# A change to a kernel

A Trainium2 kernel in Tile. Each change is traced through the code before it is run; then its result is given, and at the end why.

## The inputs

From the reference program:

~~~python
D_MODEL = 1024
BATCH = 1
SEQ = 1024
DEPTH = 1
HEAD_DIM = 64
N_ATTN_HEADS = 8
N_KV_GROUPS = 2
HEADS_PER_GROUP = N_ATTN_HEADS // N_KV_GROUPS
ATTN_WIDTH = N_ATTN_HEADS * HEAD_DIM
CONV_WIDTH = D_MODEL - ATTN_WIDTH
KV_WIDTH = N_KV_GROUPS * HEAD_DIM
N_BRANCH = 3
CMP_BLOCK = 32
CMP_STRIDE = 16
CMP_HIDDEN = 4 * HEAD_DIM
SEL_BLOCK = 64
SEL_TOPK = 16
WINDOW = 512
Q_BLOCK = 128
CONV_K = 3
D_FF = 4 * D_MODEL
IN_WIDTH = ATTN_WIDTH + 6 * KV_WIDTH + N_BRANCH * N_ATTN_HEADS + 3 * CONV_WIDTH
EPS = 1e-6
NEG = -1e30
FORCE_BONUS = 1e4
kernel_name = "nsa_shortconv_hymba_trunk"
_drawn_inputs = setup_inputs
def setup_inputs(seed: int = 0) -> dict:
    key = jax.random.key(seed)
    ks = jax.random.split(key, 16)
    f32 = jnp.float32
    def nrm(k, shape, scale):
        return jax.random.normal(k, shape, f32) * scale
    return {
        'x': nrm(ks[0], (BATCH, SEQ, D_MODEL), 1.0),
        'g_mix_norm': 1.0 + nrm(ks[1], (DEPTH, D_MODEL), 0.02),
        'w_in': nrm(ks[2], (DEPTH, D_MODEL, IN_WIDTH), D_MODEL ** -0.5),
        'g_q': 1.0 + nrm(ks[3], (DEPTH, HEAD_DIM), 0.02),
        'g_k': 1.0 + nrm(ks[4], (DEPTH, N_BRANCH, HEAD_DIM), 0.02),
        'pe_cmp': nrm(ks[5], (DEPTH, 2, CMP_BLOCK, HEAD_DIM), 0.1),
        'w_cmp1': nrm(ks[6], (DEPTH, 2, CMP_BLOCK * HEAD_DIM, CMP_HIDDEN), (CMP_BLOCK * HEAD_DIM) ** -0.5),
        'b_cmp1': nrm(ks[7], (DEPTH, 2, CMP_HIDDEN), 0.01),
        'w_cmp2': nrm(ks[8], (DEPTH, 2, CMP_HIDDEN, HEAD_DIM), CMP_HIDDEN ** -0.5),
        'b_cmp2': nrm(ks[9], (DEPTH, 2, HEAD_DIM), 0.01),
        'conv_w': nrm(ks[10], (DEPTH, CONV_K, CONV_WIDTH), CONV_K ** -0.5),
        'g_out': 1.0 + nrm(ks[11], (DEPTH, D_MODEL), 0.02),
        'w_o': nrm(ks[12], (DEPTH, D_MODEL, D_MODEL), (2 * DEPTH * D_MODEL) ** -0.5),
        'g_ffn_norm': 1.0 + nrm(ks[13], (DEPTH, D_MODEL), 0.02),
        'w_up': nrm(ks[14], (DEPTH, D_MODEL, D_FF), D_MODEL ** -0.5),
        'w_down': nrm(ks[15], (DEPTH, D_FF, D_MODEL), (2 * DEPTH * D_FF) ** -0.5),
    }
def setup_inputs(seed=0):
    import zlib
    import numpy as np
    out = dict(_drawn_inputs(seed))
    spreads = {}
    factors = {'g_mix_norm': 2.831,
     'g_q': 8.0,
     'g_k': 8.0,
     'b_cmp1': 8.0,
     'b_cmp2': 8.0,
     'g_out': 4.544,
     'g_ffn_norm': 4.103}
    for name, (base, spread) in spreads.items():
        noise = np.random.default_rng([zlib.crc32(name.encode()), seed]).standard_normal(out[name].shape)
        drawn = base * np.exp(spread * noise) if base else spread * noise
        out[name] = __import__('jax').numpy.asarray(drawn.astype(out[name].dtype))
    for name, factor in factors.items():
        out[name] = (out[name] * factor).astype(out[name].dtype)
    return out
~~~

## The kernel

This version passes the check below.

~~~python
from contextlib import ExitStack
import concourse.bass as bass
import concourse.tile as tile
from concourse import mybir
from concourse.masks import make_identity
from concourse._compat import with_exitstack
F32 = mybir.dt.float32
F32R = mybir.dt.float32r
BF16 = mybir.dt.bfloat16
AF = mybir.ActivationFunctionType
ALU = mybir.AluOpType
AX = mybir.AxisListType
PSUM = bass.MemoryType.PSUM
DRAM = bass.MemoryType.DRAM
P = 128
T = 1024
D = 1024
NT = T // P
KD = D // P
H = 8
G = 2
R = H // G
HD = 64
AW = H * HD
CW = D - AW
NCMP = T // 16
FF = 4 * D
NFF = FF // P
NPAIR = NFF // 2
CHUNK = 2
ORDER = [3, 2, 1, 0, 4, 5, 7, 6]
QUADS = ((0, 1, 2, 3), (4, 5, 6, 7))
EPS = 1e-6
TCARGS = dict(schedule_with_timeline_sim=True)
BIG = 1e35
C_KV = AW
C_GATE = AW + 6 * G * HD
C_CONV = C_GATE + 3 * H
GELU_C = 0.7978845608028654
@with_exitstack
def trunk_layer(ctx, tc, x, g_mix_norm, w_in, g_q, g_k, pe_cmp, w_cmp1, b_cmp1, w_cmp2, b_cmp2,
                conv_w, g_out, w_o, g_ffn_norm, w_up, w_down, out):
    nc = tc.nc
    x2d = x.rearrange("b t d -> (b t) d")
    out2d = out.rearrange("b t d -> (b t) d")
    w_in, g_q, g_k, pe_cmp = w_in[0], g_q[0], g_k[0], pe_cmp[0]
    w_cmp1, b_cmp1, w_cmp2, b_cmp2 = w_cmp1[0], b_cmp1[0], w_cmp2[0], b_cmp2[0]
    conv_w, w_o, w_up, w_down = conv_w[0], w_o[0], w_up[0], w_down[0]
    def pool(stack, name, bufs=1, side=None, space=None):
        kw = {}
        if side is not None:
            kw["side"] = side
        if space is not None:
            kw["space"] = space
        return stack.enter_context(tc.tile_pool(name=name, bufs=bufs, reuse_waits="tile", **kw))
    def tt(eng, o, a, b, op):
        eng.tensor_tensor(o, a, b, op=op)
    def copy_act(o, i, scale=1.0):
        nc.scalar.activation(o, i, AF.Copy, scale=scale)
    def split_psum(hi, lo, ps):
        copy_act(hi, ps)
        tt(nc.vector, lo, ps, hi.bitcast(F32), ALU.subtract)
    def mm3(ps, ah, al, bh, bl, first, last, **kw):
        nc.tensor.matmul(ps, ah, bh, start=first, stop=False, **kw)
        nc.tensor.matmul(ps, ah, bl, start=False, stop=False, **kw)
        nc.tensor.matmul(ps, al, bh, start=False, stop=last, **kw)
    def dup(ap):
        return ap.unsqueeze(1).to_broadcast([P, 2, HD])
    cst = pool(ctx, "cst")
    st = pool(ctx, "st", bufs=3)
    ident = cst.tile([P, P], F32, name="ident")
    make_identity(nc, ident)
    mhalf = cst.tile([P, H], F32, name="mhalf")
    nc.vector.memset(mhalf, -0.5)
    ones = cst.tile([P, 1], F32, name="ones")
    nc.vector.memset(ones, 1.0)
    warm = cst.tile([P, 1], F32, name="warm")
    nc.scalar.activation(warm, ones, AF.Exp)
    cols = cst.tile([P, 68], F32, name="cols")
    gates = cst.tile([P, NT, 3 * H], F32, name="gates")
    rconv = cst.tile([P, NT], F32, name="rconv")
    rffn = cst.tile([P, NT], F32, name="rffn")
    qscale = cst.tile([P, H], F32, name="qscale")
    for h in range(H):
        nc.gpsimd.memset(qscale[:, h:h + 1], 0.125 * 2.0 ** (h + 1))
    G_MIX, G_FFN, G_OUT, CONV0, PE0 = 0, 8, 16, 24, 36
    def rsqrt(o, ss, n, scale):
        t = st.tile([P, n], F32, name="rs_t", tag=f"rs{n}")
        nc.vector.tensor_scalar(t, ss, scale, EPS, op0=ALU.mult, op1=ALU.add)
        nc.gpsimd.tensor_tensor(o, t, mhalf[:, :n], op=ALU.pow)
    yacc = {}
    dram = pool(ctx, "dram", space=DRAM)
    kv_d = dram.tile([T, 2 * G * HD], F32, name="kv_d")
    q_d = dram.tile([T, 2 * AW], F32, name="q_d")
    x1_d = dram.tile([T, D], F32, name="x1_d")
    u_d = [dram.tile([7, P, 512], F32, name=f"u_d{q}") for q in range(NPAIR)]
    yp = pool(ctx, "yp")
    vp = pool(ctx, "vp")
    def y_tile(shape, name):
        return yp.tile(shape, F32, name=name, tag="y", bufs=6)
    V = {br: vp.tile([P, NT, G, 2, HD], F32R, name=f"v{br}", tag=f"v{br}") for br in ("s", "w")}
    VC = vp.tile([P, G, P], F32R, name="vc")
    nc.gpsimd.memset(VC[64:].bitcast(F32), 0.0)
    us = [y_tile([P, T + 2], f"u{i}") for i in range(2)]
    kn = [y_tile([P, 2, 2, G, 2 * HD], f"kn{i}") for i in range(4)]
    tl_stack = ExitStack()
    tlp = pool(tl_stack, "tlp")
    kcn = tlp.tile([P, 2 * HD], F32, name="kcn")
    gq_bc = tlp.tile([P, HD], F32, name="gq_bc")
    gk_bc = tlp.tile([P, 3, HD], F32, name="gk_bc")
    ht_stack = ExitStack()
    htp = pool(ht_stack, "htp")
    hTh = [htp.tile([P, KD, 512], F32R, name=f"hTh{i}") for i in range(2)]
    hTl = [htp.tile([P, KD, 512], F32R, name=f"hTl{i}") for i in range(2)]
    b_stack = ExitStack()
    wp = pool(b_stack, "wp", bufs=6, side="right")
    psB_stack = ExitStack()
    psB = pool(psB_stack, "psB", bufs=5, space=PSUM)
    def w_piece(src, shape, gcol=None, alloc=None, lo_eng=None):
        if alloc is None:
            raw = wp.tile(shape, F32, name="w_raw", bufs=2)
            hi, lo = wp.tile(shape, F32R, name="w_hi"), wp.tile(shape, F32R, name="w_lo")
        else:
            raw, hi, lo = alloc(shape)
        nc.sync.dma_start(raw, src)
        if gcol is None:
            copy_act(hi, raw)
            tt(lo_eng or nc.gpsimd, lo, raw, hi.bitcast(F32), ALU.subtract)
        else:
            for j in range(shape[1]):
                c = cols[:, gcol + j:gcol + j + 1]
                copy_act(hi[:, j], raw[:, j], scale=c)
                nc.vector.scalar_tensor_tensor(lo[:, j], raw[:, j], c, hi[:, j].bitcast(F32),
                                               op0=ALU.mult, op1=ALU.subtract)
        return hi, lo
    wiv = w_in.rearrange("(k p) n -> p k n", p=P)
    def w_chunk(c0, n, lo_eng=None):
        return [w_piece(wiv[:, 2 * j:2 * j + 2, c0:c0 + n], [P, 2, n], gcol=G_MIX + 2 * j)
                for j in range(4)]
    with ExitStack() as a:
        xp = pool(a, "xp", bufs=2, side="right")
        xts = [xp.tile([P, D], F32, name="xt", tag="xt", bufs=8) for _ in range(NT)]
        nc.sync.dma_start(xts[0], x2d[0:P])
        rows = xp.tile([68, P], F32, name="rows", bufs=1)
        nc.sync.dma_start(rows[0:8], g_mix_norm.rearrange("l (k p) -> (l k) p", p=P))
        nc.sync.dma_start(rows[8:16], g_ffn_norm.rearrange("l (k p) -> (l k) p", p=P))
        nc.sync.dma_start(rows[16:24], g_out.rearrange("l (k p) -> (l k) p", p=P))
        nc.sync.dma_start(rows[24:36], conv_w.rearrange("j (k p) -> (j k) p", p=P))
        nc.sync.dma_start(rows[36:68], pe_cmp.rearrange("k (q two) d -> (k q) (two d)", two=2))
        nc.gpsimd.dma_start(gq_bc, g_q.partition_broadcast(P))
        nc.gpsimd.dma_start(gk_bc, g_k.partition_broadcast(P))
        tp = psB.tile([P, 512], F32, name="tp", tag="tr", bufs=3)
        nc.tensor.transpose(tp[:, :68], rows, ident[:68, :68])
        nc.vector.tensor_copy(cols, tp[:, :68])
        def norm_in(tb):
            xt = xts[tb]
            junk = xp.tile([P, D], BF16, name="junk", tag="junk", bufs=1)
            ss = st.tile([P, 1], F32, name="ss")
            nc.scalar.activation(junk, xt, AF.Square, accum_out=ss)
            ri = st.tile([P, 1], F32, name="ri")
            rsqrt(ri, ss, 1, 1.0 / D)
            nc.vector.tensor_scalar(xt, xt, ri, None, op0=ALU.mult)
            for half in range(2):
                tp = psB.tile([P, 4, P], F32, name="tp", tag="tr", bufs=3)
                for j in range(4):
                    k = half * 4 + j
                    nc.tensor.transpose(tp[:, j], xt[:, k * P:(k + 1) * P], ident)
                d = (slice(None), slice(half * 4, half * 4 + 4), slice((tb % 4) * P, (tb % 4 + 1) * P))
                split_psum(hTh[tb // 4][d], hTl[tb // 4][d], tp)
        nc.sync.dma_start(xts[1], x2d[P:2 * P])
        norm_in(0)
        kv_pieces = w_chunk(C_KV, 512)
        for tb in range(2, NT):
            nc.sync.dma_start(xts[tb], x2d[tb * P:(tb + 1) * P])
        for tb in range(1, NT):
            norm_in(tb)
    def z_tokens(pieces, tbs, n, steps=iter(()), per=0):
        pss = [psB.tile([P, 512], F32, name="zp", tag="mm") for _ in tbs]
        for j, (wh, wl) in enumerate(pieces):
            for ps, tb in zip(pss, tbs):
                t = slice((tb % 4) * P, (tb % 4 + 1) * P)
                for i in range(2):
                    k = 2 * j + i
                    mm3(ps[:, :n], hTh[tb // 4][:, k, t], hTl[tb // 4][:, k, t], wh[:, i], wl[:, i],
                        k == 0, k == KD - 1)
            for _ in range(per):
                next(steps, None)
        return list(zip(tbs, pss))
    with ExitStack() as b1:
        zt = pool(b1, "zt", bufs=2, side="right")
        def k_norm(src, br, dst):
            sq = zt.tile([P, G * HD], F32, name="ksq")
            nc.scalar.activation(sq, src, AF.Square)
            ss = st.tile([P, G], F32, name="kss")
            nc.vector.tensor_reduce(ss, sq.rearrange("p (g d) -> p g d", g=G), axis=AX.X, op=ALU.add)
            ri = st.tile([P, G], F32, name="kri")
            rsqrt(ri, ss, G, 1.0 / HD)
            for g in range(G):
                nc.vector.scalar_tensor_tensor(dst[:, g].rearrange("p (a d) -> p a d", a=2),
                                               dup(src[:, g * HD:(g + 1) * HD]),
                                               ri[:, g:g + 1], dup(gk_bc[:, br]), op0=ALU.mult, op1=ALU.mult)
        def v_split(src, br, tb):
            v = V[br][:, tb]
            s = src.rearrange("p (g d) -> p g d", g=G)
            copy_act(v[:, :, 0], s)
            tt(nc.gpsimd, v[:, :, 1], s, v[:, :, 0].bitcast(F32), ALU.subtract)
        for tb, ps in (a for tbs in ((0, 1), (2, 3), (4, 5, 6, 7)) for a in z_tokens(kv_pieces, tbs, 512)):
            z = zt.tile([P, 512], F32, name="z")
            copy_act(z, ps)
            nc.scalar.dma_start(kv_d[tb * P:(tb + 1) * P], z[:, 0:256])
            k_norm(z[:, 256:384], 1, kn[tb // 2][:, tb % 2, 0])
            v_split(z[:, 384:512], "s", tb)
        cs = b1.enter_context(ExitStack())
        cp = pool(cs, "cp", side="right")
        b1_bc = cp.tile([P, 2, 256], F32, name="b1_bc")
        b2_bc = tlp.tile([P, 2, HD], F32, name="b2_bc")
        nc.gpsimd.dma_start(b1_bc, b_cmp1.partition_broadcast(P))
        nc.gpsimd.dma_start(b2_bc, b_cmp2.partition_broadcast(P))
        def compress_steps():
            for kv in range(2):
                yield
                ch = cp.tile([P, 16, HD], F32, name="ch")
                for g in range(G):
                    c0 = kv * G * HD + g * HD
                    nc.sync.dma_start(ch[g * 64:(g + 1) * 64],
                                      kv_d[:, c0:c0 + HD].rearrange("(i p) d -> i p d", p=16))
                A = {}
                for half in range(2):
                    A[half] = (cp.tile([P, 8, P], F32R, name=f"ah{half}"), cp.tile([P, 8, P], F32R, name=f"al{half}"))
                for q4 in range(2):
                    yield
                    tp = psB.tile([P, 4, P], F32, name="tp", tag="tr", bufs=3)
                    for j in range(4):
                        pp = q4 * 4 + j
                        nc.tensor.transpose(tp[:, j], ch[:, 2 * pp:2 * pp + 2], ident)
                    for half in range(2):
                        raw = zt.tile([P, 4, P], F32, name="araw")
                        c0 = PE0 + kv * 16 + half * 8 + q4 * 4
                        pe = cols[:, c0:c0 + 4].unsqueeze(2).to_broadcast([P, 4, P])
                        tt(nc.vector, raw, tp, pe, ALU.add)
                        ah, al = A[half]
                        n = P - half
                        d = slice(q4 * 4, q4 * 4 + 4)
                        copy_act(ah[:, d, :n], raw[:, :, half:])
                        tt(nc.gpsimd, al[:, d, :n], raw[:, :, half:], ah[:, d, :n].bitcast(F32), ALU.subtract)
                for half in range(2):
                    if half:
                        for a_ in A[half]:
                            nc.gpsimd.memset(a_[:, :, P - 1:P].bitcast(F32), 0.0)
                w1v = w_cmp1[kv].rearrange("(k p) n -> p k n", p=P)
                hp = psB.tile([P, 512], F32, name="hp", tag="mm")
                for j in range(4):
                    yield
                    wh, wl = w_piece(w1v[:, 4 * j:4 * j + 4], [P, 4, 256], lo_eng=nc.vector)
                    for i in range(4):
                        k = 4 * j + i
                        ah, al = A[k // 8]
                        mm3(hp[:, :256], ah[:, k % 8], al[:, k % 8], wh[:, i], wl[:, i], k == 0, k == 15)
                hx = tlp.tile([P, 256], F32, name="hx")
                tt(nc.vector, hx, hp[:, :256], b1_bc[:, kv], ALU.add)
                th = tlp.tile([P, 256], F32, name="th", tag="th")
                tt(nc.vector, th, hx, hx, ALU.mult)
                nc.vector.tensor_scalar(th, th, 0.044715, 1.0, op0=ALU.mult, op1=ALU.add)
                tt(nc.vector, th, th, hx, ALU.mult)
                nc.scalar.activation(th, th, AF.Tanh, scale=GELU_C)
                nc.vector.tensor_scalar(hx, hx, 0.5, None, op0=ALU.mult)
                nc.vector.scalar_tensor_tensor(hx, th, 1.0, hx, op0=ALU.add, op1=ALU.mult)
                yield
                tp = psB.tile([P, 4, P], F32, name="tp", tag="tr", bufs=3)
                for j in range(2):
                    nc.tensor.transpose(tp[:, j], hx[:, j * P:(j + 1) * P], ident)
                hT = tlp.tile([P, 2, P], F32, name="hT", tag="th")
                nc.vector.tensor_copy(hT, tp[:, 0:2])
                w2 = tlp.tile([P, 2, HD], F32, name="w2")
                nc.sync.dma_start(w2, w_cmp2[kv].rearrange("(j p) d -> p j d", p=P))
                yield
                if kv == 0:
                    cps = psB.tile([P, 512], F32, name="cps", tag="mm")
                    for j in range(2):
                        nc.tensor.matmul(cps[:, :HD], hT[:, j], w2[:, j], start=j == 0, stop=j == 1)
                    kc = tlp.tile([P, HD], F32, name="kc")
                    tt(nc.vector, kc, cps[:, :HD], b2_bc[:, 0], ALU.add)
                    sq = tlp.tile([P, HD], F32, name="kcsq")
                    ss = st.tile([P, 1], F32, name="ss")
                    nc.scalar.activation(sq, kc, AF.Square, accum_out=ss)
                    ri = st.tile([P, 1], F32, name="ri")
                    rsqrt(ri, ss, 1, 1.0 / HD)
                    nc.vector.scalar_tensor_tensor(kcn.rearrange("p (a d) -> p a d", a=2), dup(kc), ri,
                                                   dup(gk_bc[:, 0]), op0=ALU.mult, op1=ALU.mult)
                else:
                    for g in range(G):
                        cps = psB.tile([P, 512], F32, name="cps", tag="mm")
                        for j in range(2):
                            nc.tensor.matmul(cps[:64, :HD], hT[:, j, g * 64:(g + 1) * 64], w2[:, j],
                                             start=j == 0, stop=j == 1)
                        vc = tlp.tile([64, HD], F32, name="vcr")
                        tt(nc.vector, vc, cps[:64, :HD], b2_bc[:64, 1], ALU.add)
                        copy_act(VC[:64, g, 0:HD], vc)
                        tt(nc.vector, VC[:64, g, HD:], vc, VC[:64, g, 0:HD].bitcast(F32), ALU.subtract)
        steps = compress_steps()
        pieces = w_chunk(C_KV + 512, 280)
        for tb, ps in (a for tbs in QUADS for a in z_tokens(pieces, tbs, 280, steps, 1)):
            z = zt.tile([P, 512], F32, name="z")
            copy_act(z[:, :280], ps[:, :280])
            k_norm(z[:, 0:128], 2, kn[tb // 2][:, tb % 2, 1])
            v_split(z[:, 128:256], "w", tb)
            e = st.tile([P, 3 * H], F32, name="ge")
            nc.scalar.activation(e, z[:, 256:280], AF.Exp, scale=-1.0)
            nc.vector.tensor_scalar(e, e, 1.0, None, op0=ALU.add)
            nc.vector.reciprocal(gates[:, tb], e)
        pieces = w_chunk(0, 512, lo_eng=nc.vector)
        for tb, ps in (a for tbs in QUADS for a in z_tokens(pieces, tbs, 512, steps, 1)):
            z = zt.tile([P, 512], F32, name="z")
            copy_act(z, ps)
            sq = zt.tile([P, 512], F32, name="qsq", bufs=1)
            nc.scalar.activation(sq, z, AF.Square)
            ss = st.tile([P, H], F32, name="qss")
            nc.vector.tensor_reduce(ss, sq.rearrange("p (h d) -> p h d", h=H), axis=AX.X, op=ALU.add)
            ri = st.tile([P, H], F32, name="qri")
            rsqrt(ri, ss, H, 1.0 / HD)
            tt(nc.vector, ri, ri, qscale, ALU.mult)
            qn = zt.tile([P, H, 2, HD], F32, name="qn", bufs=1)
            for h in range(H):
                nc.vector.scalar_tensor_tensor(qn[:, h], dup(z[:, h * HD:(h + 1) * HD]), ri[:, h:h + 1],
                                               dup(gq_bc), op0=ALU.mult, op1=ALU.mult)
            nc.scalar.dma_start(q_d[tb * P:(tb + 1) * P], qn.rearrange("p h a d -> p (h a d)"))
    with ExitStack() as b2:
        mcp = pool(b2, "mcp", side="right")
        MCh = mcp.tile([P, 4, T], F32R, name="MCh")
        MCl = mcp.tile([P, 4, T], F32R, name="MCl")
        b2z = b2.enter_context(ExitStack())
        cz = pool(b2z, "cz", bufs=2, side="right")
        def z_chan(piece, th):
            wh, wl = piece
            ps = psB.tile([P, 512], F32, name="zc", tag="mm")
            for k in range(KD):
                mm3(ps, wh[:, k], wl[:, k], hTh[th][:, k], hTl[th][:, k], k == 0, k == KD - 1)
            return ps
        sqs = [cz.tile([P, 512], F32, name=f"sqs{th}", bufs=1) for th in range(2)]
        for c in range(4):
            def cpiece(which):
                c0 = C_CONV + which * CW + c * P
                return w_piece(wiv[:, :, c0:c0 + P], [P, KD, P], gcol=G_MIX)
            u = us[c % 2]
            nc.vector.memset(u[:, 0:2], 0.0)
            piece = cpiece(0)
            for th in range(2):
                ps = z_chan(piece, th)
                copy_act(u[:, 2 + th * 512:2 + (th + 1) * 512], ps)
            piece = cpiece(1)
            for th in range(2):
                ps = z_chan(piece, th)
                a = u[:, 2 + th * 512:2 + (th + 1) * 512]
                tt(nc.vector, a, ps, a, ALU.mult)
            piece = cpiece(2)
            next(steps, None)
            cw = [cols[:, CONV0 + j * 4 + c:CONV0 + j * 4 + c + 1] for j in range(3)]
            for th in range(2):
                o = th * 512
                v = cz.tile([P, 512], F32, name="cv", bufs=1)
                nc.vector.tensor_scalar(v, u[:, o:o + 512], cw[0], None, op0=ALU.mult)
                for j in (1, 2):
                    nc.vector.scalar_tensor_tensor(v, u[:, o + j:o + j + 512], cw[j], v,
                                                   op0=ALU.mult, op1=ALU.add)
                ps = z_chan(piece, th)
                tt(nc.vector, v, ps, v, ALU.mult)
                copy_act(MCh[:, c, o:o + 512], v)
                tt(nc.gpsimd, MCl[:, c, o:o + 512], v, MCh[:, c, o:o + 512].bitcast(F32), ALU.subtract)
                ceng = nc.vector if c == 3 else nc.gpsimd
                if c == 0:
                    tt(nc.gpsimd, sqs[th], v, v, ALU.mult)
                else:
                    tt(ceng, v, v, v, ALU.mult)
                    tt(ceng, sqs[th], sqs[th], v, ALU.add)
        tpk = psB.tile([P, 4, P], F32, name="tpk", tag="tr", bufs=3)
        nc.tensor.transpose(tpk[:, 0], kcn, ident)
        ht_stack.close()
        tl_stack.close()
        kp_stack = ExitStack()
        kp = pool(kp_stack, "kp")
        KW = NCMP + 2 * T
        KH = [kp.tile([P, KW], F32R, name=f"KH{g}") for g in range(G)]
        KL = kp.tile([P, KW], F32R, name="KL")
        half = [slice(g * HD, (g + 1) * HD) for g in range(G)]
        def split_keys(g, c0, n, ps):
            copy_act(KH[g][:, c0:c0 + n], ps)
            tt(nc.vector, KL[half[g], c0:c0 + n], ps[half[g]], KH[g][half[g], c0:c0 + n].bitcast(F32), ALU.subtract)
        d_sw = kp.tile([P, 1152], F32, name="d_sw")
        d_c = kp.tile([P, 120], F32, name="d_c")
        d_edge = d_sw[:, 512:640]
        for d_, n, step, base in ((d_sw[:, 0:512], 512, 1, -896), (d_sw[:, 512:1152], 640, 1, -512), (d_c, 120, 16, -865)):
            nc.gpsimd.iota(d_, pattern=[[step, n]], base=base, channel_multiplier=-1,
                           allow_small_or_imprecise_dtypes=True)
            nc.gpsimd.affine_select(d_, d_, pattern=[[-step, n]], compare_op=ALU.is_ge, fill=-1e30,
                                    base=-base, channel_multiplier=1)
        nc.gpsimd.affine_select(d_edge, d_edge, pattern=[[1, P]], compare_op=ALU.is_gt, fill=-1e30,
                                base=0, channel_multiplier=-1)
        def k_transposes(g, br, qd):
            tp = psP.tile([P, 4, P], F32, name="tp", tag="pt")
            for j in range(4):
                nc.tensor.transpose(tp[:, j], kn[qd * 2 + j // 2][:, j % 2, br, g], ident)
            c0 = NCMP + br * T + qd * 512
            split_keys(g, c0, 512, tp.rearrange("p a b -> p (a b)"))
        for g in range(G):
            split_keys(g, 0, NCMP, tpk[:, 0, g * 64:(g + 1) * 64])
        psB_stack.close()
        cps_stack = ExitStack()
        psC = pool(cps_stack, "psC", space=PSUM, side="right")
        psP = pool(cps_stack, "psP", bufs=3, space=PSUM, side="right")
        psS_stack = ExitStack()
        psS = pool(psS_stack, "psS", bufs=2, space=PSUM)
        pts = [pool(kp_stack, "pt0")]
        q_load = []
        def scores(tb, g, Qt, filler):
            Qg, Qz = Qt
            W = (tb + 1) * P
            WW = min(W, 640)
            nm = st.tile([P, R, 3], F32, name="nm")
            sm = st.tile([P, R, 3], F32, name="sm")
            Ps = []
            for r in range(R):
                h = g * R + r
                sc = -(2.0 ** -(h + 1))
                pt = pts[g].tile([P, NCMP + 640 + T], F32, name="pt", bufs=R)
                Ps.append(pt)
                k_w = NCMP + T + W - WW
                pieces = []
                for off, n in ((0, W - 512), (W - 512, 512)) if W > 512 else ((0, W),):
                    pieces.append((1, off, n, [(0, NCMP + off, n)]))
                if WW == 640:
                    pieces.append((2, 384, 256, [(0, k_w + 384, 256)]))
                    pieces.append((2, 0, 384, [(0, NCMP + T + W - WW, 384)]))
                else:
                    pieces.append((2, 0, WW, [(0, k_w, WW)]))
                pieces.append((0, 0, NCMP, [(0, 0, NCMP)]))
                base = {0: 0, 2: NCMP, 1: NCMP + 640}
                dtile = {0: (d_c, 56 - 8 * tb), 2: (d_sw, 512 + 640 - WW), 1: (d_sw, T - W)}
                banks = []
                for piece in pieces:
                    b, off, n, ks = piece
                    m = n if n == NCMP else max(n, 256)
                    for bank in banks:
                        if bank[0] + m <= 512:
                            break
                    else:
                        bank = [0, []]
                        banks.append(bank)
                    bank[1].append((b, off, n, ks[0][1], m, bank[0]))
                    bank[0] += m
                seen = set()
                for _, group in banks:
                    s_ = psS.tile([P, 512], F32, name="s_")
                    for b, off, n, k, m, s0 in group:
                        nc.tensor.matmul(s_[:, s0:s0 + m], Qg[:, r], KH[g][:, k:k + m], start=True, stop=False)
                        nc.tensor.matmul(s_[:, s0:s0 + m], Qz[:, r], KL[:, k:k + m], start=False, stop=True)
                    for b, off, n, k, m, s0 in group:
                        o = base[b] + off
                        dd, d0 = dtile[b]
                        if b == 1 and d0 + off >= 512:
                            d0 += P
                        acc = nm[:, r, b:b + 1]
                        nc.vector.tensor_tensor_reduce(out=pt[:, o:o + n], in0=s_[:, s0:s0 + n],
                                                       in1=dd[:, d0 + off:d0 + off + n],
                                                       scale=sc, scalar=acc if b in seen else 1e20,
                                                       op0=ALU.add, op1=ALU.min, accum_out=acc)
                        seen.add(b)
                for b, o, n in ((1, base[1], W), (2, base[2], WW), (0, 0, NCMP)):
                    nc.scalar.activation(pt[:, o:o + n], pt[:, o:o + n], AF.Exp, bias=nm[:, r, b:b + 1],
                                         scale=-1.0, accum_out=sm[:, r, b:b + 1])
                for _ in range(-(-len(filler) // (R - r))):
                    filler.pop(0)()
            rr = st.tile([P, R, 3], F32, name="rr")
            nc.vector.tensor_scalar(rr, sm, 1e-30, None, op0=ALU.max)
            nc.vector.reciprocal(rr, rr)
            tt(nc.vector, rr, rr, gates[:, tb, g * 12:(g + 1) * 12].rearrange("p (r b) -> p r b", b=3), ALU.mult)
            return Ps, rr
        def queries(tb):
            Qs = []
            for g in range(G):
                qx = kp.tile([P, R, 2, HD], F32, name="qx", bufs=1)
                q_load.append(nc.sync.dma_start(qx.rearrange("p h a d -> p (h a d)"),
                                                q_d[tb * P:(tb + 1) * P, g * 512:(g + 1) * 512]))
                tp = psP.tile([P, 4, P], F32, name="tpq", tag="pt")
                for r in range(R):
                    nc.tensor.transpose(tp[:, r], qx[:, r].rearrange("p a d -> p (a d)"), ident)
                Qg = kp.tile([P, R, P], F32R, name="Qg", bufs=3)
                Qz = kp.tile([P, R, P], F32R, name="Qz", bufs=2)
                copy_act(Qg, tp)
                lo = half[1 - g]
                nc.gpsimd.memset(Qz[lo].bitcast(F32), 0.0)
                nc.gpsimd.tensor_copy(Qz[half[g]], Qg[half[g]])
                tt(nc.vector, Qg[lo], tp[lo], Qg[lo].bitcast(F32), ALU.subtract)
                Qs.append((Qg, Qz))
            return Qs
        ssc = psS.tile([P, 512], F32, name="s_")[:, :NT]
        for tb in range(NT):
            nc.tensor.matmul(ssc[:, tb:tb + 1], sqs[tb // 4][:, (tb % 4) * P:(tb % 4 + 1) * P], ones,
                             start=True, stop=True)
        rsqrt(rconv, ssc, NT, 1.0 / CW)
        b2z.close()
        xq = pool(b2, "xq", bufs=1, side="right")
        wov = w_o.rearrange("(k p) n -> p k n", p=P)
        pieces = [w_piece(wov[:, 4 + c:5 + c], [P, 1, D], gcol=G_OUT + 4 + c) for c in range(4)]
        kts = [(i % 2, i // 2 % 2, i // 4) for i in range(8)]
        for i in range(4):
            k_transposes(*kts.pop(0))
        for it, tb in enumerate(ORDER):
            xt = xq.tile([P, D], F32, name="xt") if it >= 6 else y_tile([P, D], f"y{tb}")
            nc.sync.dma_start(xt, x2d[tb * P:(tb + 1) * P])
            t = slice(tb * P, (tb + 1) * P)
            for nh in range(2):
                n = slice(nh * 512, (nh + 1) * 512)
                tag, bufs = (("ot", 2), ("ot", 2), ("ms", 1))[(it * 2 + nh) % 3]
                ps = psC.tile([P, 512], F32, name="wc", tag=tag, bufs=bufs)
                for c in range(4):
                    wh, wl = pieces[c]
                    mm3(ps, MCh[:, c, t], MCl[:, c, t], wh[:, 0, n], wl[:, 0, n], c == 0, c == 3)
                nc.vector.scalar_tensor_tensor(xt[:, n], ps, rconv[:, tb:tb + 1], xt[:, n],
                                               op0=ALU.mult, op1=ALU.add)
            if it < 6:
                yacc[tb] = xt
            else:
                nc.gpsimd.dma_start(x1_d[tb * P:(tb + 1) * P], xt)
            for i in range(2):
                if kts:
                    k_transposes(*kts.pop(0))
            if it == 3:
                Qn = queries(ORDER[0])
                first = scores(ORDER[0], 0, Qn[0], [])
    b_stack.close()
    e1 = pool(ctx, "e1", side="right")
    with ExitStack() as c_:
        wo_p = pool(c_, "wo_p", bufs=4, side="right")
        pp_ = pool(c_, "pp_", bufs=2, side="right")
        pq = pool(c_, "pq", bufs=2, side="right")
        pts.append(pool(c_, "pt1", side="right"))
        wo_pc = []
        def load_wo():
            for c in range(4):
                wo_pc.append(w_piece(wov[:, c:c + 1], [P, 1, D], gcol=G_OUT + c,
                                     alloc=lambda sh: (e1.tile(sh, F32, name="w_raw", tag="x"), wo_p.tile(sh, F32R, name="w_hi"), wo_p.tile(sh, F32R, name="w_lo"))))
        def weigh(tb, g, Ps, rr, osb):
            nw = min(tb + 1, 5)
            steps = []
            og = osb[:, g * 256:(g + 1) * 256].rearrange("p (r d) -> p r d", r=R)
            def load(o, n):
                tp = psP.tile([P, 4, P], F32, name="tp", tag="pt")
                for r in range(R):
                    nc.tensor.transpose(tp[:n, r], Ps[r][:, o:o + n], ident)
                ph = pq.tile([P, 4, P], F32R, name="ph", bufs=3)
                pl = pq.tile([P, 4, P], F32R, name="pl", bufs=3)
                split_psum(ph[:n], pl[:n], tp[:n])
                return ph[:n], pl[:n]
            def use(ot, first, last, ph, pl, v):
                if first:
                    ot.append(psC.tile([P, 512], F32, name="ot", tag="ot", bufs=2))
                nc.tensor.matmul(ot[0], v, ph, start=first, stop=False)
                nc.tensor.matmul(ot[0], v, pl, start=False, stop=last)
            def tail(ot, b):
                oTs = pq.tile([P, 512], F32, name="oTs", bufs=2)
                copy_act(oTs, ot[0])
                ops = psC.tile([P, R, 2, HD], F32, name="ops", tag="ms", bufs=1)
                for r in range(R):
                    nc.tensor.transpose(ops[:, r].rearrange("p a d -> p (a d)"), oTs[:, r * P:(r + 1) * P], ident)
                t = pq.tile([P, R, 2, HD], F32, name="ot_s", bufs=2)
                c = rr[:, :, b:b + 1].unsqueeze(3).to_broadcast([P, R, 2, HD])
                tt(nc.vector, t, ops, c, ALU.mult)
                if b == 1:
                    tt(nc.gpsimd, og, t[:, :, 0], t[:, :, 1], ALU.add)
                else:
                    tt(nc.gpsimd, og, og, t[:, :, 0], ALU.add)
                    tt(nc.gpsimd, og, og, t[:, :, 1], ALU.add)
            def flat(a):
                return a.rearrange("p a d -> p (a d)")
            fifo = []
            def drain(n):
                while len(fifo) > n:
                    ot, first, last, hl, v, b = fifo.pop(0)
                    use(ot, first, last, *hl, v)
                    if last:
                        tail(ot, b)
            def block(ot, first, last, o, n, v, b):
                hl = load(o, n)
                drain(2)
                fifo.append((ot, first, last, hl, v, b))
            for b, blocks in ((1, [(NCMP + 640 + j * P, P, flat(V["s"][:, j, g])) for j in range(tb + 1)]),
                              (2, [(NCMP + j * P, P, flat(V["w"][:, tb + 1 - nw + j, g])) for j in range(nw)]),
                              (0, [(0, P, VC[:, g])])):
                ot = []
                for i, a in enumerate(blocks):
                    steps.append(lambda a=(ot, i == 0, i == len(blocks) - 1) + a + (b,): block(*a))
            steps.append(lambda: drain(0))
            return steps
        def junk():
            return pp_.tile([P, AW], BF16, name="jk", bufs=1)
        def finish(tb, osb):
            x1 = yacc[tb]
            ss = st.tile([P, 1], F32, name="ss")
            nc.scalar.activation(junk(), osb, AF.Square, accum_out=ss)
            ri = st.tile([P, 1], F32, name="ri")
            rsqrt(ri, ss, 1, 1.0 / AW)
            tp = psC.tile([P, 4, P], F32, name="tpo", tag="ms", bufs=1)
            for c in range(4):
                nc.tensor.transpose(tp[:, c], osb[:, c * P:(c + 1) * P], ident)
            mh = pp_.tile([P, 4, P], F32R, name="mh", bufs=1)
            ml = pp_.tile([P, 4, P], F32R, name="ml", bufs=1)
            split_psum(mh, ml, tp)
            for nh in range(2):
                n = slice(nh * 512, (nh + 1) * 512)
                ps = (psC.tile([P, 512], F32, name="wa", tag="ot", bufs=2) if nh and tb == ORDER[-1] else
                      psC.tile([P, 512], F32, name="wa", tag="ms", bufs=1))
                for c in range(4):
                    wh, wl = wo_pc[c]
                    mm3(ps, mh[:, c], ml[:, c], wh[:, 0, n], wl[:, 0, n], c == 0, c == 3)
                nc.vector.scalar_tensor_tensor(x1[:, n], ps, ri, x1[:, n], op0=ALU.mult, op1=ALU.add)
            ss = st.tile([P, 1], F32, name="ss")
            nc.scalar.activation(osb.bitcast(BF16), x1, AF.Square, accum_out=ss)
            rsqrt(rffn[:, tb:tb + 1], ss, 1, 1.0 / D)
        def load_x1(tb):
            yacc[tb] = e1.tile([P, D], F32, name=f"y{tb}", tag="x")
            load_y(tb)
        def load_y(tb):
            nc.gpsimd.dma_start(yacc[tb], x1_d[tb * P:(tb + 1) * P])
        filler = []
        order = ORDER
        for it, tb in enumerate(order):
            Qs = Qn
            if it == NT - 2:
                load_x1(tb)
            osb = pp_.tile([P, AW], F32, name="osb")
            for g in range(G):
                Ps, rr = scores(tb, g, Qs[g], filler) if it + g else first
                if g == 0 and it + 1 < NT:
                    Qn = queries(order[it + 1])
                if it == 0 and g == 0:
                    with tc.issue_after(q_load[1].ins):
                        load_wo()
                filler = weigh(tb, g, Ps, rr, osb)
                if g == G - 1:
                    filler.append(lambda a=(tb, osb): finish(*a))
        kp_stack.close()
        psS_stack.close()
        e_ = ctx
        TH = [order[-1] // 4 ^ 1, order[-1] // 4]
        yl = pool(e_, "yl")
        yacc[order[-1]] = yl.tile([P, D], F32, name="ylast")
        load_y(order[-1])
        up_stack = ExitStack()
        ea = pool(up_stack, "ea")
        psE = pool(e_, "psE", space=PSUM)
        h2 = {}
        def up_ps(name):
            return psE.tile([P, 512], F32, name=name, tag="up", bufs=2)
        def unit(name):
            return eu.tile([P, 512], F32, name=name, tag="us", bufs=11)
        def h2_half(tb, half, ps=up_ps):
            xn = unit("xn")
            nc.vector.tensor_scalar(xn, yacc[tb][:, half * 512:(half + 1) * 512], rffn[:, tb:tb + 1], None,
                                    op0=ALU.mult)
            tp = ps("tp").rearrange("p (a b) -> p a b", a=4)
            for j in range(4):
                nc.tensor.transpose(tp[:, j], xn[:, j * P:(j + 1) * P], ident)
            d = (slice(None), slice(half * 4, half * 4 + 4), slice((tb % 4) * P, (tb % 4 + 1) * P))
            split_psum(h2[tb // 4, 0][d], h2[tb // 4, 1][d], tp)
        def h2_tiles(pl_, th):
            for i in range(2):
                h2[th, i] = pl_.tile([P, KD, 512], F32R, name=f"h2{th}{i}")
        h2_tiles(ea, TH[0])
        er = pool(up_stack, "er")
        raw01 = [er.tile([P, KD, P], F32, name="raw", bufs=2) for _ in range(2)]
        eu = pool(up_stack, "eu")
        early = [tb for tb in order if tb // 4 == TH[0]]
        filler[2:2] = [lambda a=(tb, half): h2_half(*a) for tb in early[:-1] for half in range(2)]
        filler[-1:-1] = [lambda a=(early[-1], half): h2_half(*a) for half in range(2)]
        for f in filler:
            f()
    cps_stack.close()
    ed = pool(up_stack, "ed")
    eh = pool(up_stack, "eh")
    ew = pool(e_, "ew", side="right")
    psX = pool(e_, "psX", bufs=4, space=PSUM)
    psZ = pool(e_, "psZ", bufs=2, space=PSUM)
    wuv = w_up.rearrange("(k p) n -> p k n", p=P)
    wdv = w_down.rearrange("(f p) n -> p f n", p=P)
    SLOT = ["A11", "S2", "S3", "A22", "S1", "S4", "A12"]
    WANT = ["B11", "T2", "T3", "T4", "T1", "B22", "B21"]
    def w_unit(early=False):
        pl_, n = (ed, 4) if early else (ew, 6)
        return [pl_.tile([P, 512], F32R, name="we", tag=f"w{q}", bufs=n) for q in "hl"]
    def up_weights(f):
        raw = raw01.pop(0) if raw01 else er.tile([P, KD, P], F32, name="raw", bufs=2)
        nc.sync.dma_start(raw, wuv[:, :, f * P:(f + 1) * P])
        res = []
        for k in range(KD):
            if k % 4 == 0:
                hi, lo = [a.rearrange("p (k n) -> p k n", k=4) for a in w_unit(f < 2)]
            c = cols[:, G_FFN + k:G_FFN + k + 1]
            copy_act(hi[:, k % 4], raw[:, k], scale=c)
            nc.vector.scalar_tensor_tensor(lo[:, k % 4], raw[:, k], c, hi[:, k % 4].bitcast(F32),
                                           op0=ALU.mult, op1=ALU.subtract)
            res.append((hi[:, k % 4], lo[:, k % 4]))
        return res
    def up(w, th, name):
        ps = up_ps("up")
        for k in range(KD):
            mm3(ps, *w[k], h2[th, 0][:, k], h2[th, 1][:, k], k == 0, k == KD - 1)
        rl = eu.tile([P, 512], F32, name="rl", bufs=2)
        nc.scalar.activation(rl, ps, AF.Relu)
        u = unit(name)
        tt(nc.gpsimd, u, rl, rl, ALU.mult)
        return u
    def second_half():
        h2_tiles(eh, TH[1])
        for tb in order:
            if tb // 4 == TH[1]:
                for half in range(2):
                    h2_half(tb, half, lambda name: psX.tile([P, 512], F32, name=name, tag="x"))
    def sums(q, A):
        def put(name):
            nc.scalar.dma_start(u_d[q][SLOT.index(name)], A[name])
        def comb(name, a, b, op):
            A[name] = unit(name)
            tt(nc.gpsimd, A[name], A[a], A[b], op)
            put(name)
        put("A11")
        put("A12")
        comb("S3", "A11", "A21", ALU.subtract)
        put("A22")
        comb("S1", "A21", "A22", ALU.add)
        comb("S2", "S1", "A11", ALU.subtract)
        comb("S4", "A12", "S2", ALU.subtract)
    for q in range(NPAIR):
        A = {}
        if q == 0:
            ws = []
            for j in range(2):
                ws.append(up_weights(2 * q + j))
                A[f"A1{j + 1}"] = up(ws[j], TH[0], "u")
            second_half()
            for j in range(2):
                A[f"A2{j + 1}"] = up(ws[j], TH[1], "u")
        else:
            for j in range(2):
                w = up_weights(2 * q + j)
                for i in range(2):
                    A[f"A{i + 1}{j + 1}"] = up(w, TH[i], "u")
        sums(q, A)
    up_stack.close()
    eU = pool(e_, "eU")
    eR = pool(e_, "eR")
    eT = pool(e_, "eT")
    def down_raw(q):
        raw = (vp.tile([P, 2, D], F32, name="wd", tag=("vs", "vw")[q % 2]) if q % 4 < 2 else
               eR.tile([P, 2, D], F32, name="wd", bufs=2))
        nc.sync.dma_start(raw, wdv[:, 2 * q:2 * q + 2])
        B = {f"B{j + 1}{n + 1}": raw[:, j, n * 512:(n + 1) * 512] for j in range(2) for n in range(2)}
        B["T3"], B["T2"] = [eT.tile([P, 512], F32, name=n, bufs=2) for n in ("T3", "T2")]
        tt(nc.gpsimd, B["T3"], B["B22"], B["B12"], ALU.subtract)
        return B
    def down_comb(B, name):
        if name == "T2":
            B["T1"] = B["B12"]
            tt(nc.gpsimd, B["T1"], B["B12"], B["B11"], ALU.subtract)
            tt(nc.gpsimd, B["T2"], B["B22"], B["T1"], ALU.subtract)
        if name == "T4":
            B["T4"] = B["T2"]
            tt(nc.gpsimd, B["T4"], B["B21"], B["T2"], ALU.subtract)
        return B[name]
    def split(pair, raw, eng):
        hi, lo = pair
        copy_act(hi, raw)
        tt(eng, lo, raw, hi.bitcast(F32), ALU.subtract)
        return hi, lo
    ACC = [(0, 0), (0, 1), (1, 1), (1, 0), (1, 1), (0, 1), (0, 0)]
    for c in range(NPAIR // CHUNK):
        qs = range(c * CHUNK, (c + 1) * CHUNK)
        Bs = [down_raw(q) for q in qs]
        X = [None] * 4
        for p in range(7):
            ops = []
            for i, q in enumerate(qs):
                ur = eR.tile([P, 512], F32, name="ur", bufs=10)
                nc.sync.dma_start(ur, u_d[q][p])
                u = split([eU.tile([P, 512], F32R, name="uu", tag=f"u{h}", bufs=10) for h in "hl"], ur,
                          nc.gpsimd if i else nc.vector)
                w = split(w_unit(), down_comb(Bs[i], WANT[p]), nc.vector if i else nc.gpsimd)
                ops.append((u, w))
            ih, n = ACC[p]
            for j in range(4):
                if p == 0:
                    X[j] = psX.tile([P, 512], F32, name="X", tag="x")
                elif p in (4, 6):
                    X[j] = psZ.tile([P, 512], F32, name="Z", tag="z") if j % 2 else up_ps("Z")
                t = slice(j * P, (j + 1) * P)
                for i, ((uh, ul), (wh, wl)) in enumerate(ops):
                    mm3(X[j], uh[:, t], ul[:, t], wh, wl, i == 0 and p in (0, 4, 6), i == CHUNK - 1, skip_group_check=True)
                tb = TH[ih] * 4 + j
                y = yacc[tb][:, n * 512:(n + 1) * 512]
                tt(nc.vector, y, X[j], y, ALU.add)
                if c == NPAIR // CHUNK - 1 and p >= 3:
                    nc.sync.dma_start(out2d[tb * P:(tb + 1) * P, n * 512:(n + 1) * 512], y)
_INS = ['x', 'g_mix_norm', 'w_in', 'g_q', 'g_k', 'pe_cmp', 'w_cmp1', 'b_cmp1', 'w_cmp2', 'b_cmp2',
        'conv_w', 'g_out', 'w_o', 'g_ffn_norm', 'w_up', 'w_down']
_OUTS = [((1, T, D), 'float32')]
def kernel(**inputs):
    import numpy as _np
    import concourse.bacc as _bacc
    import concourse.tile as _tile
    from concourse import mybir as _mybir
    from concourse.bass_utils import run_bass_kernel_spmd as _run
    nc = _bacc.Bacc("TRN2", target_bir_lowering=False, num_devices=1)
    arrays, args = {}, []
    for name in _INS:
        a = _np.ascontiguousarray(inputs[name])
        arrays[f"in_{name}_dram"] = a
        args.append(nc.dram_tensor(f"in_{name}_dram", a.shape, _mybir.dt.from_np(a.dtype), kind="ExternalInput").ap())
    for i, (shape, dtype) in enumerate(_OUTS):
        dt = _mybir.dt.from_np(_np.dtype(dtype))
        args.append(nc.dram_tensor(f"out_{i}_dram", shape, dt, kind="ExternalOutput").ap())
    with _tile.TileContext(nc, **TCARGS) as tc:
        trunk_layer(tc, *args)
    r = _run(nc, [arrays], core_ids=[0])
    got = tuple(r.results[0][f"out_{i}_dram"] for i in range(len(_OUTS)))
    return got[0]
~~~

## The check

Each version is built for the chip and then run in the instruction-level simulator with its race detector on. The run must end, and the outputs must be finite and agree with the reference within bounds. A version can fail by a data race, a semaphore race, a deadlock, NaN or inf, wrong values, a read of memory that it has not written, or a refusal by the build. The simulator fills memory that was never written with NaN and refuses most reads of bytes that still belong to an earlier tile. Tile gives a tile its slot at its first write; tiles of one tag take their slots in the order in which the code first writes them, while other ready work may be reordered; a deadlock over slots is found when the kernel is built.

## Change 1, to the kernel above

~~~diff
--- before.py
+++ after.py
@@ -645,16 +645,17 @@
         yl = pool(e_, "yl")
         yacc[order[-1]] = yl.tile([P, D], F32, name="ylast")
         load_y(order[-1])
+        ed = pool(e_, "ed")
         up_stack = ExitStack()
         ea = pool(up_stack, "ea")
         psE = pool(e_, "psE", space=PSUM)
         h2 = {}
         def up_ps(name):
             return psE.tile([P, 512], F32, name=name, tag="up", bufs=2)
-        def unit(name):
-            return eu.tile([P, 512], F32, name=name, tag="us", bufs=11)
-        def h2_half(tb, half, ps=up_ps):
-            xn = unit("xn")
+        def keep(name, dt=F32):
+            return ed.tile([P, 512], dt, name=name, tag="e", bufs=8)
+        def h2_half(tb, half, ps=up_ps, xn_alloc=keep):
+            xn = xn_alloc("xn")
             nc.vector.tensor_scalar(xn, yacc[tb][:, half * 512:(half + 1) * 512], rffn[:, tb:tb + 1], None,
                                     op0=ALU.mult)
             tp = ps("tp").rearrange("p (a b) -> p a b", a=4)
@@ -668,16 +669,16 @@
         h2_tiles(ea, TH[0])
         er = pool(up_stack, "er")
         raw01 = [er.tile([P, KD, P], F32, name="raw", bufs=2) for _ in range(2)]
-        eu = pool(up_stack, "eu")
         early = [tb for tb in order if tb // 4 == TH[0]]
         filler[2:2] = [lambda a=(tb, half): h2_half(*a) for tb in early[:-1] for half in range(2)]
         filler[-1:-1] = [lambda a=(early[-1], half): h2_half(*a) for half in range(2)]
         for f in filler:
             f()
     cps_stack.close()
-    ed = pool(up_stack, "ed")
+    eu = pool(up_stack, "eu")
     eh = pool(up_stack, "eh")
     ew = pool(e_, "ew", side="right")
+    eT = pool(e_, "eT", side="right")
     psX = pool(e_, "psX", bufs=4, space=PSUM)
     psZ = pool(e_, "psZ", bufs=2, space=PSUM)
     wuv = w_up.rearrange("(k p) n -> p k n", p=P)
@@ -685,8 +686,11 @@
     SLOT = ["A11", "S2", "S3", "A22", "S1", "S4", "A12"]
     WANT = ["B11", "T2", "T3", "T4", "T1", "B22", "B21"]
     def w_unit(early=False):
-        pl_, n = (ed, 4) if early else (ew, 6)
-        return [pl_.tile([P, 512], F32R, name="we", tag=f"w{q}", bufs=n) for q in "hl"]
+        if early:
+            return [keep("we", F32R) for _ in "hl"]
+        return [ew.tile([P, 512], F32R, name="we", tag=f"w{q}", bufs=6) for q in "hl"]
+    def unit(name):
+        return eu.tile([P, 512], F32, name=name, tag="us", bufs=11)
     def up_weights(f):
         raw = raw01.pop(0) if raw01 else er.tile([P, KD, P], F32, name="raw", bufs=2)
         nc.sync.dma_start(raw, wuv[:, :, f * P:(f + 1) * P])
@@ -700,13 +704,13 @@
                                            op0=ALU.mult, op1=ALU.subtract)
             res.append((hi[:, k % 4], lo[:, k % 4]))
         return res
-    def up(w, th, name):
+    def up(w, th):
         ps = up_ps("up")
         for k in range(KD):
             mm3(ps, *w[k], h2[th, 0][:, k], h2[th, 1][:, k], k == 0, k == KD - 1)
         rl = eu.tile([P, 512], F32, name="rl", bufs=2)
         nc.scalar.activation(rl, ps, AF.Relu)
-        u = unit(name)
+        u = unit("u")
         tt(nc.gpsimd, u, rl, rl, ALU.mult)
         return u
     def second_half():
@@ -714,7 +718,7 @@
         for tb in order:
             if tb // 4 == TH[1]:
                 for half in range(2):
-                    h2_half(tb, half, lambda name: psX.tile([P, 512], F32, name=name, tag="x"))
+                    h2_half(tb, half, lambda name: psX.tile([P, 512], F32, name=name, tag="x"), unit)
     def sums(q, A):
         def put(name):
             nc.scalar.dma_start(u_d[q][SLOT.index(name)], A[name])
@@ -731,24 +735,24 @@
         comb("S4", "A12", "S2", ALU.subtract)
     for q in range(NPAIR):
         A = {}
-        if q == 0:
+        if q in (0, NPAIR - 1):
             ws = []
             for j in range(2):
                 ws.append(up_weights(2 * q + j))
-                A[f"A1{j + 1}"] = up(ws[j], TH[0], "u")
-            second_half()
+                A[f"A1{j + 1}"] = up(ws[j], TH[0])
+            if q == 0:
+                second_half()
             for j in range(2):
-                A[f"A2{j + 1}"] = up(ws[j], TH[1], "u")
+                A[f"A2{j + 1}"] = up(ws[j], TH[1])
         else:
             for j in range(2):
                 w = up_weights(2 * q + j)
                 for i in range(2):
-                    A[f"A{i + 1}{j + 1}"] = up(w, TH[i], "u")
+                    A[f"A{i + 1}{j + 1}"] = up(w, TH[i])
         sums(q, A)
     up_stack.close()
     eU = pool(e_, "eU")
     eR = pool(e_, "eR")
-    eT = pool(e_, "eT")
     def down_raw(q):
         raw = (vp.tile([P, 2, D], F32, name="wd", tag=("vs", "vw")[q % 2]) if q % 4 < 2 else
                eR.tile([P, 2, D], F32, name="wd", bufs=2))
@@ -779,7 +783,7 @@
         for p in range(7):
             ops = []
             for i, q in enumerate(qs):
-                ur = eR.tile([P, 512], F32, name="ur", bufs=10)
+                ur = keep("ur")
                 nc.sync.dma_start(ur, u_d[q][p])
                 u = split([eU.tile([P, 512], F32R, name="uu", tag=f"u{h}", bufs=10) for h in "hl"], ur,
                           nc.gpsimd if i else nc.vector)
~~~

### Trace

1. The hunks, in order.
 - `ed` now opens in `e_`, after `yl` and before `up_stack`. New `keep` takes tag `e`, 8 slots of 2 KiB. `h2_half` gains `xn_alloc=keep`. The early `unit` goes.
 - `eu` opens after `cps_stack.close()`, where `ed` used to open. `eT` opens on the right after `ew`.
 - `w_unit(True)` returns two `keep` tiles in F32R. `unit` is defined after `eu`.
 - `up` drops its name argument. `second_half` passes `unit`.
 - The q==0 order also applies to q==15.
 - The late `eT` goes.
 - `ur` comes from `keep` instead of `eR` with 10 buffers.

2. Names. The default `xn_alloc=keep` is bound when `h2_half` is defined, and `def keep` stands above it. `unit` is called only from `second_half`, `up` and `sums`, all run after its definition and after `eu` exists. The filler lambdas pass `(tb, half)`, so they take `keep` and never touch `eu`. The calls to `up` in the q loop all have two arguments now. `eT` is read in `down_raw`, after it opens. No stale name remains.

3. Pool nesting. On the left, `ctx` holds `yl`, `ed`; `up_stack` holds `ea`, `er`, `eu`, `eh` above them. `up_stack.close()` frees those four from the top, leaving `ed` below `eU` and `eR`. On the right the `c_` pools close before `ew` and `eT` open over `e1`. Last in, first out holds on both sides. `psE` keeps its place, and PSUM stays at 2+4+2 banks.

4. Space while `c_` is open. Fixed left part:
 - `cst` and `st`, about 3,400 B;
 - `yp`, 6 × 4,128 = 24,768 B (the `u` tiles of 4,104 B set the slot);
 - `vp`, 8,192 + 8,192 + 1,024 = 17,408 B;
 - `yl`, 4,096 B.

 That makes about 49,672 B. Add `ed` 16,384, `ea` 32,768 and `er` 8,192: 107,016 B. On the right, `e1` 4,096, `wo_p` 32,768, `pp_` 9,216, `pq` 20,480 and `pt1` 27,648 make 94,208 B. The sum is 201,224 B. Before, `eu` (11 × 2,048 + 2 × 2,048 = 26,624) stood in place of `ed`, giving 211,464 B, so this phase shrinks by 10,240 B.

5. Space in the up phase, where `eT` is extra: 49,672 + `ed` 16,384 + `ea` 32,768 + `er` 8,192 + `eu` 26,624 + `eh` 32,768 + `e1` 4,096 + `ew` 24,576 + `eT` 8,192 = 203,272 B. The Trainium skill gives about 208 KiB usable per partition, so about 9,500 B are spare. The total also lies below the 211,464 B that the passing kernel had while `c_` was open. In the down phase `eR` loses 20,480 B of `ur`; the total there is near 160,000 B.

6. Tag `e`, first trips. `TH` is [0, 1] because `order[-1]` is 6, and `early` is [3, 2, 1, 0]. Eight `xn` tiles are written, filling slots 0 to 7. Each is read by four PE transposes into `tp`, emitted at once, so each can be released. Then `up_weights(0)` makes two units of hi and lo, four tiles, and `up_weights(1)` four more: tiles 9 to 16, exactly 8.

7. Does q=0 need a ninth tile while all eight are held? `ws` keeps the eight weight tiles through `second_half()` until `up(ws[j], TH[1])`. Between, `second_half` allocates its eight `xn` through `unit`, from tag `us`, and `h2_half(..., unit)` never reaches `keep`. The next `keep` call is `ur`, in the down phase, after the last read of the `ws` tiles in code. No cycle arises. Within a unit the first writes go hi by `copy_act`, then lo by `scalar_tensor_tensor`, the order of the two `keep` calls.

8. Tag `us` during q=0: A11 and A12 are held, `xn` tiles pass through, then A21 and A22 and the four sums. At most 8 named tiles are live against 11 slots, plus transients that precede A21. The `xn` tiles wait only for transposes into `psX` tag `x` (4 banks), which are drained by `split_psum`.

9. Last pair, q=15. `up_weights(30)` and `up_weights(31)` take `ew`: two units each, so 4 of 6 slots per tag are held. A11, A12, A21, A22 are all present when `sums` runs, under the same keys. `second_half` is guarded by `if q == 0`, so `h2` is not rebuilt. A middle pair, q=7, keeps the old loop. The products are the same, only in another order.

10. Types in a shared slot: `xn` and `ur` are F32, `we` is F32R; all are 2,048 B. The F32R tiles are written as F32R by ScalarE and VectorE before a matmul reads them, so the operands are as legal as before. `ur` is read by `copy_act` and by a subtract on VectorE or GpSimd from SBUF, all allowed.

11. `ur` can now be loaded before `up_stack` closes: does anything order it behind the `u_d` store? The store is `nc.scalar.dma_start(u_d[q][...])`, the load `nc.sync.dma_start(ur, u_d[q][p])`. The Trainium skill states that two DMAs are ordered only by waiting on the first one's completion semaphore. `u_d[q]` is a tile of a Tile DRAM pool, so its read after write is tracked and gets that wait; the pool closing was never the link. The other end, `ur` over a `we` slot, is a slot release that depends on all its readers, the TensorE matmuls among them.

12. Down loop. Each p takes two `ur`; p=0 to 3 fill 8 slots, and p=4 reuses slots released by the two reads in `split`. Nothing keeps a `ur` longer, so 8 instead of 10 costs only prefetch. At c=7, p=6 the pattern is unchanged.

13. `eT` opened early. T3 of q=0 may be computed during the up phase once `wd` has landed in tag `vs`, after the readers of `V`. T3 and T2 have two slots each for two q per chunk; chunk 1 waits for the splits of chunk 0 that are earlier in code. `down_comb` writes T1 over B12 after T3 has read it, and that write after read is tracked.

14. `ed` lies over bytes of the closed `kp_stack`. Readers of keys and of `pt0` were emitted earlier: `scores(6, 1)` popped all fillers of g=0, and the remaining ones read `pt1`. The reuse waits therefore point backward and cannot close a cycle.

15. Weighing. No fault was found. The riskiest new access is the early `ur` load from `u_d` into a slot of the q=0 weights; the tracked `u_d` tile and the release of tag `e` close it, together with `second_half` using `unit`. Space in the phases counted is below the earlier peak. The forecast is a pass.

Verdict before the run: it passes the check (chance of passing: 88 in 100).

### Result

The version passed the check. It also gave the right result on a Trainium2 chip.

## Why change 1 passed

A near version deadlocked:

~~~text
DeadlockException: Deadlock detected!
Tile wd_10959 (needed by I-10960, InstDMACopy from kernel.py::759) is waiting for a slot of tag 'vs' of pool 'vp' (bufs=1); all of that tag's slots are held by wd_10231.
Tile wd_10964 (needed by I-10965, InstDMACopy from kernel.py::759) is waiting for a slot of tag 'vw' of pool 'vp' (bufs=1); all of that tag's slots are held by wd_10236.
Tile xn_7451 (needed by I-7452, InstTensorScalarPtr from kernel.py::659) is waiting for a slot of tag 'e' of pool 'ed' (bufs=8); all of that tag's slots are held by we_7350, we_7351, we_7360, we_7361, we_7400, we_7401, we_7410, we_7411.
[cut]
~~~

From that version to this one:

~~~diff
--- before.py
+++ after.py
@@ -655,6 +655,6 @@
         def keep(name, dt=F32):
             return ed.tile([P, 512], dt, name=name, tag="e", bufs=8)
-        def h2_half(tb, half, ps=up_ps):
-            xn = keep("xn")
+        def h2_half(tb, half, ps=up_ps, xn_alloc=keep):
+            xn = xn_alloc("xn")
             nc.vector.tensor_scalar(xn, yacc[tb][:, half * 512:(half + 1) * 512], rffn[:, tb:tb + 1], None,
                                     op0=ALU.mult)
@@ -719,5 +719,5 @@
             if tb // 4 == TH[1]:
                 for half in range(2):
-                    h2_half(tb, half, lambda name: psX.tile([P, 512], F32, name=name, tag="x"))
+                    h2_half(tb, half, lambda name: psX.tile([P, 512], F32, name=name, tag="x"), unit)
     def sums(q, A):
         def put(name):
~~~

The easiest place to break is pair q=0. `ws` holds both results of `up_weights` across `second_half()`. Each `up_weights(f)` with f < 2 makes two units of hi and lo, four tiles, so two calls hold all eight slots of tag `e`. They are freed only by `up(ws[j], TH[1])`, which reads the `h2` half that `second_half` fills. If its `xn` tiles also came from `keep`, they would wait for slots that only later work can release.

The argument `unit` in `h2_half(tb, half, lambda name: ..., unit)` prevents this: the eight `xn` go to tag `us`, with 11 slots. A11 and A12 plus eight `xn` make ten.

The near version had `xn = keep("xn")` for both halves. Its message shows this: `xn_7451` waits for tag `e`, whose eight slots are held by `we_7350` to `we_7411`, all weight tiles. The `wd` waits on `vs` and `vw` are likely downstream.

The deciding rule, that a slot is reused only after its tile's last reader, comes from the code and the message.

The trace in hindsight. The forecast was right. Step 7 decided it: it asked whether q=0 needs a ninth `keep` tile while eight are held, and closed it with `unit`; step 8 checked the 11 slots. The space totals recount to 201,224 B and 203,272 B. The pass settles the doubts on early `ur` loads (step 11), eight `ur` slots (step 12) and early `eT` (step 13) for the checker; the chip run gave the right result as well.

To carry over. When a change makes two kinds of tile share one tag, count the tiles held across every call in between, and where they fill the tag, check that this call takes no slot of that tag if its output is needed before the held tiles are released.
